# A change to a kernel

A Trainium2 kernel in raw Bass. Each change is traced through the code before it is run; then its result is given, and at the end why.

## The inputs

From the reference program:

~~~python
D_MODEL = 2048
BATCH = 1
SEQ = 256
DEPTH = 1
D_MIX = D_MODEL
D_SSD = D_MIX // 2
SSD_HEAD_DIM = 64
SSD_HEADS = D_SSD // SSD_HEAD_DIM
SSD_GROUPS = 2
SSD_HEADS_PER_GROUP = SSD_HEADS // SSD_GROUPS
SSD_STATE = 128
SSD_CONV = 5
SSD_CHUNK = 128
SSD_CONV_DIM = D_SSD + 2 * SSD_GROUPS * SSD_STATE
D_POOL = D_MIX - D_SSD
POOL_WINDOWS = (2, 4, 8, 16)
POOL_GROUPS = len(POOL_WINDOWS)
POOL_GROUP_DIM = D_POOL // POOL_GROUPS
D_IN_PROJ = D_SSD + SSD_CONV_DIM + 2 * SSD_HEADS + D_POOL
D_FF = 5632
FFN_CONV = 3
D_PLE = 256
EPS = 1e-6
F32 = jnp.float32
DEPTH_2 = 2
N_MIXERS = 2
N_FOX_LAYERS = (DEPTH_2 + 1) // 2
N_RET_LAYERS = DEPTH_2 // 2
FOX_HEAD_DIM = 128
FOX_HEADS = D_MODEL // FOX_HEAD_DIM
FOX_WIDTH = FOX_HEADS * FOX_HEAD_DIM
FOX_BLOCK = 128
FOX_IN_COLS = 4 * FOX_WIDTH + FOX_HEADS
RET_QK_DIM = 256
RET_HEADS = D_MODEL // RET_QK_DIM
RET_V_DIM = 2 * RET_QK_DIM
RET_QK_WIDTH = RET_HEADS * RET_QK_DIM
RET_V_WIDTH = RET_HEADS * RET_V_DIM
RET_CHUNK = 128
def setup_inputs(seed=0):
    out = dict(first_inputs(seed))
    for name, value in second_inputs(seed + 1).items():
        if name != "x":
            out[name + "_2"] = value
    return out
def setup_inputs(seed=0):
    import zlib
    import numpy as np
    out = dict(_drawn_inputs(seed))
    spreads = {}
    factors = {'mix_norm_pre': 2.675,
     'mix_norm_post': 3.727,
     'ssd_conv_b': 3.243,
     'ssd_norm': 5.015,
     'ffn_norm_pre': 3.505,
     'ffn_norm_post': 4.981,
     'ffn_conv_b': 5.13,
     'ple_norm_pre': 8.0,
     'ple_norm_post': 5.334,
     'fox_q_gain_2': 8.0,
     'fox_k_gain_2': 8.0,
     'ssd_d': 4.978}
    for name, (base, spread) in spreads.items():
        noise = np.random.default_rng([zlib.crc32(name.encode()), seed]).standard_normal(out[name].shape)
        drawn = base * np.exp(spread * noise) if base else spread * noise
        out[name] = __import__('jax').numpy.asarray(drawn.astype(out[name].dtype))
    for name, factor in factors.items():
        out[name] = (out[name] * factor).astype(out[name].dtype)
    return out
~~~

## The kernel

This version passes the check below. Parts that the changes do not touch are left out, as marked.

~~~python
import itertools
from collections import namedtuple
from contextlib import ExitStack
import numpy as np
import concourse.bass as bass
from concourse import mybir
F32 = mybir.dt.float32
FR = mybir.dt.float32r
ALU = mybir.AluOpType
ACT = mybir.ActivationFunctionType
AX = mybir.AxisListType.X
T = 256
D = 2048
KT = D // 128
# ... lines 15 to 23 left out
STARTS = [(0, 1), (1, 1), (2, 1), (3, 1), (4, 4), (8, 4), (12, 4)]
# ... lines 25 to 36 left out
for _name, _n in (("ident", 128), ("ones", 128), ("tri_up", 256), ("tri_lo", 256),
# ... lines 38 to 41 left out
def shape_constants():
# ... lines 43 to 51 left out
    parts = {"ident": np.eye(128, dtype=np.float32), "ones": one, "tri_up": np.hstack([up, one]),
# ... lines 53 to 57 left out
    for g, k in enumerate((2, 4, 8, 16)):
# ... lines 59 to 67 left out
Use = namedtuple("Use", "mat col k0 n cols block first last part", defaults=("",))
# ... lines 69 to 81 left out
def layout():
    uses, placed, count = [], [], {"tile": 0, "step": 0}
    def begin(kind, arg, operand, form="turned", cols=256):
        n = 2 if cols >= 256 else 1
        b = Block(kind, arg, operand, form, cols, count["tile"], n)
        count["tile"] += n
        return b
# ... lines 89 to 91 left out
    def late(u, *step):
        place(u, 0, step)
    def use(b, mat, col, k0, n, first=True, last=True):
        uses.append(Use(mat, col, k0, n, b.cols, b, first, last))
        if last:
            place(len(uses) - 1, 1, (b.kind, b))
        return len(uses) - 1
    def block(kind, arg, operand, mat, col, ks, form="turned", cols=256):
        b = begin(kind, arg, operand, form, cols)
        for k0, n in ks:
            u = use(b, mat, col, k0, n, (k0, n) == ks[0], (k0, n) == ks[-1])
        return u
    def side_by_side(*blocks, form="turned", cols=256):
        pair = [begin(kind, arg, operand, form, cols) for kind, arg, operand, _, _ in blocks]
        full = [(k, 1024 // cols) for k in range(0, 16, 1024 // cols)]
        for k in full:
# ... lines 108 to 113 stand in the diff
                placed[i] = (u, 2, v0, seq, step)
    def natural_out(kind, operand, mat, ks, last, ahead=None, lag=LAG, lead=2):
        first, rest = ks[:len(ks) - last], ks[len(ks) - last:]
        pair = []
        for c in range(2):
            b = begin(kind, c, operand, "natural", 512)
            pair.append(b)
            for k in first:
                u = use(b, mat, 512 * c, *k, first=k == ks[0], last=False)
        flush(u)
        for c in range(2):
            for k in rest:
                use(pair[c], mat, 512 * c, *k, first=False, last=k == ks[-1])
        block(kind, 2, operand, mat, 1024, ks, "natural", 512)
        if ahead is None:
            return block(kind, 3, operand, mat, 1536, ks, "natural", 512)
        return skewed(kind, 3, operand, mat, 1536, ks, ahead, lag, lead)
    def paired_out(kind, operand, mat, k, *plans, mixes=()):
        begun = len(uses) - 1
        for c, (start, groups, end) in zip((0, 2), plans):
            pair = [begin(kind, c + j, operand, "natural", 512) for j in range(2)]
            touched = set()
            def plain(j, p):
                first, last = j not in touched, j == 1 and (1, p) == end[-1]
                touched.add(j)
                use(pair[j], mat, 512 * (c + j), k + 2 * p, 2, first, last)
            def part(name, row, col, first, last=False):
                uses.append(Use(mat, 512 * (c + col), row, 1, 1024, pair[0], first, last, name))
# ... lines 142 to 144 left out
            for p, *between in groups:
                first, last, row = p == groups[0][0], p == groups[-1][0], k + 2 * p
                a = part("upper", row, 0, first)
                late(max(a - 7, begun + 2) if k else a - 7, "sums", a)
                part("lower", row + 1, 0, first)
                for piece in between[:1]:
                    plain(*piece)
                part("pair_sums", row, 0, first)
                d = part("full_sums", row, 0, first, last)
# ... lines 154 to 167 left out
    def pairs(*k0):
        return [(k, 2) for k in k0]
    def skewed(kind, arg, operand, mat, col, ks, after, lag=LAG, lead=2):
        b = begin(kind, arg, operand, "skew", 512)
        n = len(ks)
        behind = 0
        for i, k in enumerate(ks):
            u = use(b, mat, col, *k, first=i == 0, last=i == n - 1)
# ... lines 176 to 184 left out
    full = [(k, 4) for k in range(0, 16, 4)]
# ... lines 186 to 197 left out
    xa0 = ("xa", 0)
    for c, col in ((8, 2048), (10, 2304), (0, 1024), (2, 1280), (4, 1536), (6, 1792)):
        e = block("conv", c, xa0, "w_in", col, STARTS if c == 8 else full)
        d, cuts = {8: 5, 10: 3}.get(c, 1), (0, 3, 5)
        late(e + d, "conv_scale", c)
        for i, (lo, hi) in enumerate(zip(cuts, cuts[1:])):
# ... lines 204 to 208 left out
        if c == 0:
            e = block("dt", 0, xa0, "w_in", 2560, [(0, 16)], "stacked", cols=32)
# ... lines 211 to 213 left out
                t = e + (7 if h else 8) + 19 * (h // 2) // 4 + 2 * (h % 2)
                late(t, "decay", h)
                late(t + 1, "decay_args", h)
                late(t + 2, "decay_exp", h)
                late(t + 3, "head_w", h)
                late(t + 5, "head_out", h)
# ... lines 220 to 233 stand in the diff
        if c in (2, 6):
            n = e + (3 if c == 6 else 6)
# ... lines 236 to 244 stand in the diff
                              {(6, 1): [("rms_turn", 0, 0)], (7, 1): [("rms_turn", 0, 1)]})
    late(n + 4, "load_post", 0)
    late(n + 11, "load_x_again")
    m = ends["mix"]
    place(m, 4, ("rms", 0))
    place(m, 4, ("gate_pads",))
# ... lines 251 to 257 left out
    for half in range(2):
        for q in range(11):
# ... lines 260 to 263 left out
            else:
                e = block("gate", f, ("xa", 1), "w_ffn_up", 128 * f, full)
# ... lines 266 to 269 left out
            e = v or block("val", f, ("xa", 1), "w_ffn_up", FF + 128 * f, full)
# ... lines 271 to 285 left out
    for c in range(4):
        u = block("ple", c, ("p",), "w_ple", 512 * c, [(0, 2)], "natural", 512)
    ends["ple"] = u
    late(u + 4, "load_post", 2)
    for i, n in enumerate((2, 2, 3, 4, 5, 6, 7, 8)):
# ... lines 291 to 293 left out
    block("pgate", 2, ("xa", 2), "w_ple_gate", 1024, nat, "natural", 512)
# ... lines 295 to 299 left out
    for g in range(4):
        def gates(i):
            e = block("fgate", (g, i), xa3, "fox_w_in", 3 * D + 512 * g + 128 * i, full)
            late(e + 1, "fgate_silu", g, i)
        def values():
# ... lines 305 to 311 left out
            block("fv", g, xa3, "fox_w_in", 2 * D + 512 * g, nat, "natural", 512)
        def normed(w, col):
            e = block(w, g, xa3, "fox_w_in", col + 512 * g, nat, "natural", 512)
# ... lines 315 to 317 left out
        def heads(e, attend):
            for i, (n, late_by) in enumerate(zip((4, 5, 7, 8), attend)):
# ... lines 320 to 371 left out
    for u, _, _, _, step in sorted(placed, key=lambda p: p[:4]):
# ... lines 373 to 385 left out
    def of(self, *name):
        return self.sem, self.known[name] if self.known else 1
# ... lines 388 to 393 left out
        self.engine, self.passed = engine, {}
    def wait_ge(self, sem, n):
        if n > self.passed.get(sem.name, 0):
            self.engine.wait_ge(sem, n)
            self.passed[sem.name] = n
# ... lines 399 to 421 left out
def block_kernel(nc, a, out):
# ... lines 423 to 427 left out
    with ExitStack() as ctx:
# ... lines 429 to 443 left out
        S1 = sb("S1", [128, 16, T])
# ... lines 445 to 449 left out
        X = sb("X", [128, 1632])
# ... lines 451 to 460 left out
        rows = sb("rows", [128, 2 * T], FR)
        bank = [ctx.enter_context(nc.psum_tensor(f"bank{i}", [128, 512], F32)) for i in range(8)]
# ... lines 463 to 469 left out
        par_in, con_in, counts_in, x_again, p_in, post_in, rows_in, stored = (
            semaphore(n) for n in ("par", "con", "counts", "x_again", "p", "post", "rows", "stored"))
        names = ("piece_tile", "side", "w_high", "w_low", "x_high", "x_low", "squares", "act_evac", "act_val",
                 "vec_evac", "vec_val", "pool_val")
# ... lines 474 to 484 left out
        ident, ones, up, lo = cc("ident"), cc("ones"), cc("tri_up"), cc("tri_lo")
# ... lines 486 to 493 left out
        upads = [[X[:, o + 272 * i:o + 272 * i + 272] for i in range(2)] for o in (544, 0)]
        ubuf = [X[:, 1088 + 272 * i:1088 + 272 * i + 272] for i in range(2)]
        xnat = flat(S2[:, 0:8, :]).rearrange("p (s c) -> p s c", s=2)
# ... lines 497 to 619 left out
        def x_tile(j):
# ... lines 621 to 623 left out
            k0, n = STARTS[i]
# ... lines 625 to 628 left out
        def sync_program(sp, q):
# ... lines 630 to 648 left out
            for u in range(-1, N):
                if u >= 0:
                    load(u + 8)
                for step, *k in at[u]:
                    if step == "start":
                        sp.dma_start(par[:, 0:KT], a["par"][:, 0:KT]).then_inc(pre_in, 16)
                        for i, (k0, n) in enumerate(STARTS):
                            load(i)
                            if i >= JOINED:
                                sp.dma_start(hT[:, k0:k0 + n, :], x_view[:, k0:k0 + n, :]).then_inc(x_in[i], 16)
# ... lines 659 to 661 left out
                    elif step == "load_par":
                        sp.dma_start(con[:, 0:256], a["con"][:, 0:256]).then_inc(con_in, 16)
                        sp.dma_start(par[:, KT:], a["par"][:, KT:]).then_inc(par_in, 16)
                    elif step == "load_con":
                        sp.dma_start(con[:, 256:], a["con"][:, 256:]).then_inc(tables_in, 16)
                    elif step == "load_counts":
                        q.wait_ge(*x_low.of("xa", 0, KT - 1))
# ... lines 669 to 690 left out
                    elif step == "load_p":
                        q.wait_ge(*vec_evac.of("tile", tile_of["mix", 3] + 1))
# ... lines 693 to 714 left out
        def tensor_program(pe, q):
# ... lines 716 to 718 left out
            def piece(u):
# ... lines 720 to 740 left out
                for k in range(s.n):
                    x = operand(b.operand, s.k0 + k)
                    q.wait_ge(*x_low.of(*b.operand, s.k0 + k))
# ... lines 744 to 777 left out
            def combined(u):
# ... lines 779 to 790 left out
                def mixture(v):
                    q.wait_ge(*x_low.of("mixed", s.k0 // 2))
# ... lines 793 to 821 left out
                m.then_inc(*piece_tile.both(*([("tile", n), ("tile", n + 1)] if s.last else []), ("used", u)))
            def halved(u, t):
# ... lines 824 to 826 left out
                for k in range(s.n):
                    x = operand(b.operand, s.k0 + k).rearrange("p (a t) -> p a t", a=2)[:, :, 128 * t:128 * t + 128]
                    q.wait_ge(*x_low.of(*b.operand, s.k0 + k, t))
# ... lines 830 to 856 left out
            def half_piece(u, j):
# ... lines 858 to 864 left out
                for k in range(s.n):
                    x = operand(b.operand, s.k0 + k)
                    q.wait_ge(*x_low.of(*b.operand, s.k0 + k, *([j] if b.kind in ("rv", "fv") else [])))
# ... lines 868 to 874 left out
            def turn_quad(i):
# ... lines 876 to 883 left out
                for n in range(4):
                    m = pe.transpose(B[:, 128 * n:128 * n + 128],
                                     hn[:, t, 512 * c + 128 * n:512 * c + 128 * n + 128], ident)
# ... lines 887 to 890 left out
            for u in range(-1, N):
# ... lines 892 to 896 left out
                if u == HALVED[-1]:
                    for i, v in enumerate(HALVED):
                        halved(v, 1)
                        rms_turn(0, 4 + i)
                for step, *k in at[u]:
# ... lines 902 to 907 left out
                    elif step == "layer_norm" and k[0]:
                        q.wait_ge(rows_in, 32)
                        for c in range(4):
                            q.wait_ge(*(x_low.of("ret", 31), act_evac.of("ret_norm", 7, 0), act_evac.of("ret_norm", 7, 1),
                                        x_low.of("ret", 29))[c])
                            mm(bank[4 + c][:, :], ident, rowb[:, 512 * c:512 * c + 512], True)
# ... lines 914 to 921 left out
                    elif step == "h_row":
                        q.wait_ge(*vec_val.of("h_column", 0))
                        q.wait_ge(*x_low.of("quad", 0, 4))
                        for t in range(2):
                            m = mm(bank[4][:, 128 * t:128 * t + 128], rsn[:, t:t + 1].broadcast_to((128, 128)), ident,
                                   t == 0, t == 1)
                        m.then_inc(*side("h_row"))
                    elif step == "x_row":
                        q.wait_ge(*vec_val.of("rsn"))
                        q.wait_ge(con_in, 16)
                        for t in range(2):
                            m = mm(bank[4][:, 128 * t:128 * t + 128], rsn[:, t:t + 1].broadcast_to((128, 128)), ident,
                                   t == 0, t == 1)
                        m.then_inc(*side("x_row"))
                    elif step == "dt_turn":
                        q.wait_ge(*vec_evac.of("tile", tile_of["dt", 0]))
                        q.wait_ge(con_in, 16)
                        for t in range(2):
                            m = pe.transpose(bank[7][:, 64 * t:64 * t + 64], ev[0:64, 4, 128 * t:128 * t + 128],
                                             ident[0:64, 0:64])
                        m.then_inc(*side("dt_turn"))
                    elif step == "cums":
# ... lines 944 to 955 left out
                        mm(bank[7][0:16, 256:384], d0b, lo[:, 128:256], False, True).then_inc(*side("rows"))
                    elif step == "make_cb":
                        q.wait_ge(*act_evac.of("x_row"))
                        for g in range(2):
                            q.wait_ge(*act_val.of("conv", 8 + g))
                            q.wait_ge(*act_val.of("conv", 10 + g))
                            for s in range(2):
                                m = mm(bank[4 + g][:, 256 * s:256 * s + 256], S1[:, 8 + g, 128 * s:128 * s + 128],
                                       S1[:, 10 + g, :], True, True)
# ... lines 965 to 974 stand in the diff
                        B = bank[4 + h % 2]
                        q.wait_ge(*(act_evac.of("args", h - 2) if h >= 2 else vec_val.of("cb", h, 5)))
                        q.wait_ge(*vec_val.of("rows"))
                        q.wait_ge(*act_val.of("hot"))
                        mm(B[:, :], hot[:, h:h + 1].broadcast_to((128, 128)), rows[:, :], True,
                           True).then_inc(*side("decay", h))
                    elif step == "head_out":
# ... lines 982 to 986 left out
                        q.wait_ge(*act_evac.of("xnat", c))
                        q.wait_ge(*vec_val.of("w", h - 1, 5))
                        q.wait_ge(*vec_val.of("w", h, 5))
                        for t in range(2):
                            for i in range(2):
                                mm(bank[6][64 * i:64 * i + 64, 0:256], xnat[:, t, 64 * (h - 1 + i):64 * (h + i)],
                                   W[i][:, 256 * t:256 * t + 256], t == 0)
                            for i in range(2):
                                m = mm(bank[6][64 * i:64 * i + 64, 128 * t:128 * t + 128],
                                       xnat[:, t, 64 * (h - 1 + i):64 * (h + i)], wt[2 * i + t], False, t == 1)
                        m.then_inc(*side.both(("y", h - 1), ("y", h)))
                    elif step == "z_norm":
                        g, = k
                        q.wait_ge(*(act_evac.of("z_norm", 0) if g else act_evac.of("xnat", 7)))
# ... lines 1001 to 1006 left out
                    elif step == "forget_turn":
                        q.wait_ge(*vec_evac.of("tile", tile_of["forget", 0]))
                        q.wait_ge(*x_low.of("quad", 2, 7))
                        for t in range(2):
                            m = pe.transpose(bank[7][:, 32 * t:32 * t + 32], ev[0:32, 4, 128 * t:128 * t + 128],
                                             ident[0:32, 0:32])
# ... lines 1013 to 1021 left out
                    elif step in ("fq_turn", "fk_turn"):
# ... lines 1023 to 1031 left out
                        for t in range(2):
                            q.wait_ge(*vec_evac.of("tile", tile_of[w, g] + t))
                        for i in range(4):
                            for t in range(2):
                                o = 256 * (i % 2) + 128 * t
                                m = pe.transpose(bank[6 + i // 2][:, o:o + 128], qkn[w][:, t, 128 * i:128 * i + 128], ident)
                            if i % 2:
                                m.then_inc(*side(w + "_turn", g, i // 2))
                    elif step == "scores":
# ... lines 1041 to 1051 left out
                        mm(B[:, 0:384], hot[:, h:h + 1].broadcast_to((128, 128)), rows[:, 0:384], False,
# ... lines 1053 to 1105 left out
        def scalar_program(act, q):
# ... lines 1107 to 1192 left out
            for u in range(-1, N):
                if 0 <= u < N - AHEAD and u not in HELD_BACK:
                    split(u + AHEAD)
                for step, *k in at[u]:
                    if step == "start":
# ... lines 1198 to 1200 left out
                        for i, (k0, n) in enumerate(STARTS):
# ... lines 1202 to 1204 left out
                            for j in range(k0, k0 + n):
                                act.activation(xa[:, j, 0:T], x_tile(j), ACT.Copy,
                                               scale=pc("mix_pre", j)).then_inc(*x_high("xa", 0, j))
                    elif step == "hot":
                        q.wait_ge(con_in, 16)
                        act.activation(rows[:, 0:T], con[:, 0:T], ACT.Copy, scale=0.0)
                        act.activation(rows[:, T:2 * T], con[:, 0:T], ACT.Copy, scale=0.0).then_inc(*act_val("no_rows"))
                        act.activation(hot[0:32, :], ident[0:32, 0:16], ACT.Copy)
                        act.activation(hot[32:64, :], ident[32:64, 32:48], ACT.Copy)
                        act.activation(hot[64:128, :], ident[64:128, 0:16], ACT.Copy).then_inc(*act_val("hot"))
# ... lines 1215 to 1234 left out
                    elif step == "conv_taps" and k[1] == 0:
                        c, _, _ = k
                        q.wait_ge(par_in, 16)
                        for j in range(2):
# ... lines 1239 to 1242 left out
                            act.activation(conv_y(c, j), conv_pad(c, j)[:, 0:T], ACT.Identity, scale=pc("conv_w", 5 * (c + j)),
                                           bias=pc("conv_b", c + j)).then_inc(*act_val("tap", c, j))
                    elif step == "conv_silu":
                        c, = k
                        for j in range(2):
                            q.wait_ge(*vec_val.of("tap", c, j, 4))
                            act.activation(S1[:, c + j, :], conv_y(c, j), ACT.Silu).then_inc(*act_val("conv", c + j))
                    elif step == "dt_turn":
                        logs_of("dt", dtv, 64)
                    elif step == "cums":
                        q.wait_ge(*side.of("rows"))
                        act.activation(rowf, bank[7][0:16, :], ACT.Copy).then_inc(*act_evac("rows"))
                        q.wait_ge(*act_evac.now())
                        q.wait_ge(*act_val.of("no_rows"))
                        act.activation(rows[0:16, :], rowf, ACT.Copy).then_inc(*act_val("rows"))
                    elif step == "xnat":
# ... lines 1259 to 1265 stand in the diff
                        q.wait_ge(*side.of("decay", h))
                        q.wait_ge(*vec_val.of("sums"))
                        if h >= 2:
                            q.wait_ge(*vec_val.of("w", h - 2, 3))
                        for first, last, src, n in ((0, 256, 0, h), (256, 384, 128, 32 + h), (384, 512, 256, 16 + h),
                                                    (512, 768, 256, 48 + h)):
                            m = act.activation(E[h % 2][:, first:last], bank[4 + h % 2][:, src:src + last - first],
# ... lines 1273 to 1278 left out
                    elif step == "pool_split":
                        g, = k
                        for j in range(2):
                            q.wait_ge(*pool_val.of("pool", g, j, "y"))
                            if g >= 2:
                                q.wait_ge(*piece_tile.of("tile", tile_of["pool_out", g - 2] + 1))
                            act.activation(xt(16 + 2 * (g % 2) + j)[:, 0:T], pool_y(g, j),
                                           ACT.Copy).then_inc(*x_high("pin", g, j))
                    elif step == "pool_out_split":
                        g, = k
                        for j in range(2):
                            q.wait_ge(*vec_evac.of("tile", tile_of["pool_out", g] + j))
# ... lines 1291 to 1297 left out
                    elif step == "z_square":
                        c, = k
                        for i in (c, c + 1):
# ... lines 1301 to 1303 left out
                            act.activation(sq[:, i % 2, :], S1[:, i, :], ACT.Square).then_inc(*squares("z", i))
# ... lines 1305 to 1311 left out
                    elif step == "z_split":
                        for i in (k[0], k[0] + 1):
                            q.wait_ge(*vec_val.of("z_normed", i))
                            act.activation(xb[:, i, 0:T], S1[:, i, :], ACT.Copy).then_inc(*x_high("xb", i))
# ... lines 1316 to 1334 left out
                    elif step == "fold":
# ... lines 1336 to 1344 left out
                        act.activation(folded(kind, c, 0, 0), bank[5][:, :], ACT.Copy).then_inc(*act_evac("first", kind, c))
# ... lines 1346 to 1352 left out
                    elif step == "down1":
# ... lines 1354 to 1356 left out
                        for t in range(2):
                            q.wait_ge(*vec_evac.of("tile", k[0].tile + t))
# ... lines 1359 to 1444 left out
                    elif step == "fgate_silu":
                        g, i = k
                        for j in range(2):
                            q.wait_ge(*vec_evac.of("tile", tile_of["fgate", (g, i)] + j))
# ... lines 1449 to 1452 left out
                    elif step == "forget_sums":
                        q.wait_ge(*vec_val.of("forget_row"))
                        act.activation(rows[0:16, 0:128], rowf[:, 0:128], ACT.Copy)
                        act.activation(rows[0:16, 128:384], rowf[:, 0:T], ACT.Copy).then_inc(*act_val("forget_rows"))
# ... lines 1457 to 1572 left out
        def vector_program(dve, q):
# ... lines 1574 to 1582 left out
            def add_halves(o, b):
                return dve.tensor_reduce(o, halves(b), AX, ALU.add)
# ... lines 1585 to 1609 left out
            def add_out(l, t, c, n):
# ... lines 1611 to 1613 left out
                m.then_inc(*vec_evac("tile", n))
                q.wait_ge(*vec_evac.now())
# ... lines 1616 to 1668 left out
            def grow(r, i):
# ... lines 1670 to 1676 left out
                q.wait_ge(*(vec_val.of("weighted", r, t, c) if r else vec_evac.of("tile", tile_of["mix", c] + t)))
                stt((hn if r == 2 else hx)[:, t, cols], sn[:, t, cols], fr[:, t:t + 1], hx[:, t, cols], ALU.mult,
                    ALU.add).then_inc(*vec_val("grown", r, i))
            def rms_low(r, i):
# ... lines 1681 to 1683 left out
                def names(js, last):
                    return ([("quad", r, i)] if last else []) + [("xa", r + 1, j, t) for j in js] + (
# ... lines 1686 to 1704 left out
            def conv_add(b):
                c = b.arg
                for j in range(2):
                    n = b.tile + j
                    q.wait_ge(*pool_val.of("pads"))
                    if c not in (8, 10):
# ... lines 1711 to 1716 stand in the diff
                    n = b.tile + j
                    q.wait_ge(*(pool_val.of("z_gate", c - 4 + j) if c >= 4 else x_low.of("pin", 2 + c // 2, j)))
                    q.wait_ge(*piece_tile.of("tile", n))
                    add_halves(z_y(c, j), bank[n % 4]).then_inc(*vec_evac("tile", n))
                    if c == 6:
                        q.wait_ge(*act_evac.of("x_row"))
                        q.wait_ge(*vec_evac.now())
                        tt(z_y(c, j), z_y(c, j), rs[:, :], ALU.mult).then_inc(*vec_val("z_scale", c + j))
            for u in range(-1, N):
# ... lines 1726 to 1732 stand in the diff
                for step, *k in at[u]:
                    if step == "start":
                        dve.memset(eps6, 1e-6)
                        dve.memset(eps128, 128e-6)
                        dve.memset(eps5, 1e-5).then_inc(*vec_val("eps"))
                        dve.memset(rs[:, :], 0.0).then_inc(*vec_val("zeros"))
                        for i, (k0, n) in enumerate(STARTS):
                            split(i)
                            for j in range(k0, k0 + n):
# ... lines 1742 to 1757 left out
                    elif step == "conv_taps":
                        c, first, last = k
                        for i in range(max(first, 1), last):
                            for j in range(2):
                                p, y = conv_pad(c, j), conv_y(c, j)
                                q.wait_ge(*(vec_val.of("tap", c, j, i - 1) if i > 1 else act_val.of("tap", c, j)))
                                stt(y, p[:, i:i + T], pc("conv_w", 5 * (c + j) + i), y, ALU.mult,
                                    ALU.add).then_inc(*vec_val("tap", c, j, i))
                    elif step == "dt":
                        n = k[0].tile
                        q.wait_ge(*piece_tile.of("tile", n))
                        add_halves(ev[0:64, 4, :], bank[n % 4][0:64, :]).then_inc(*vec_evac("tile", n))
# ... lines 1770 to 1786 left out
                    elif step == "cums":
                        q.wait_ge(*side.of("sums"))
                        dve.tensor_copy(A, bank[6][:, 0:64]).then_inc(*vec_val("sums"))
                        q.wait_ge(*act_val.of("rows"))
                        tt(rows[32:48, :], rowf, f32(rows[0:16, :]), ALU.subtract).then_inc(*vec_val("rows"))
                    elif step == "mask_cb":
                        q.wait_ge(*side.of("cb"))
                        q.wait_ge(tables_in, 16)
                        for g in range(2):
                            for n, (src, mask) in enumerate(((0, up[:, 0:128]), (128, None), (384, up[:, 0:128]),
# ... lines 1797 to 1814 left out
                            ALU.mult).then_inc(*vec_val("w", h, 2))
                        stt(t1, e_[:, 256:384], dtv[:, 32 + h:33 + h], c[:, 256:384], ALU.mult,
                            ALU.mult).then_inc(*vec_val.both(("w", h, 3), ("w", h, 5)))
                    elif step == "head_out":
                        h, = k
                        if h % 2:
                            c = h // 2
# ... lines 1822 to 1834 stand in the diff
                            x = xt(16 + 2 * (g % 2) + j)
                            q.wait_ge(*x_high.of("pin", g, j))
                            tt(x[:, T:2 * T], pool_y(g, j), f32(x[:, 0:T]), ALU.subtract).then_inc(*x_low("pin", g, j))
                    elif step == "pool_out":
                        g = k[0].arg
                        for j in range(2):
                            n = k[0].tile + j
# ... lines 1842 to 1844 left out
                                q.wait_ge(*side.of("dt_turn"))
                            q.wait_ge(*piece_tile.of("tile", n))
                            add_halves(ev[:, 4 + j, :], bank[n % 4]).then_inc(*vec_evac("tile", n))
                    elif step == "pool_out_split":
                        g, = k
                        for j in range(2):
                            i = 8 + 2 * g + j
# ... lines 1852 to 1859 stand in the diff
                        dve.reciprocal(rs2[:, :], rs2[:, :]).then_inc(*vec_val("z_root", g))
                    elif step == "z_split":
                        first, = k
                        q.wait_ge(*vec_val.of("z_root", first // 4))
                        for i in (first, first + 1):
                            stt(S1[:, i, :], S1[:, i, :], pc("ssd_norm", i), rs2[:, :], ALU.mult,
                                ALU.mult).then_inc(*vec_val("z_normed", i))
                        for i in (first, first + 1):
                            q.wait_ge(*x_high.of("xb", i))
                            tt(xb[:, i, T:2 * T], S1[:, i, :], f32(xb[:, i, 0:T]), ALU.subtract).then_inc(*x_low("xb", i))
                    elif step == "mix" and k[0].arg < 3:
                        c = k[0].arg
                        q.wait_ge(*x_high.of("xb", 7))
                        for t in range(2):
                            n = k[0].tile + t
                            q.wait_ge(*squares.of("ss", 0, t, c))
                            weigh(0, t, c, bank[n % 4][:, :]).then_inc(*vec_evac("tile", n))
                    elif step == "rms":
                        r, = k
                        if r == 0:
                            n = tile_of["mix", 3]
                            rms_sum(0, 0)
                            weigh(0, 0, 3, bank[n % 4][:, :]).then_inc(*vec_evac("tile", n))
# ... lines 1883 to 1888 left out
                            weigh(0, 1, 3, bank[(n + 1) % 4][:, :]).then_inc(*vec_evac("tile", n + 1))
# ... lines 1890 to 1940 left out
                    elif step == "gate":
                        for j in range(2):
# ... lines 1943 to 1945 left out
                            add_halves(gpad[f % 4][:, 1:257], bank[n % 4]).then_inc(*vec_evac("tile", n))
# ... lines 1947 to 1962 left out
                    elif step == "val":
                        for j in range(2):
# ... lines 1965 to 1970 left out
                            add_halves(vbuf[f % 4], bank[n % 4]).then_inc(*vec_evac("tile", n))
# ... lines 1972 to 1981 left out
                    elif step == "fold":
                        kind, c, d = k
                        x = [[folded(kind, c, t, j) for j in range(2)] for t in range(2)]
                        q.wait_ge(*act_evac.of("first", kind, c))
# ... lines 1986 to 1994 left out
                    elif step == "down0" and 0 in IN_PAIRS:
                        c = k[0].arg
                        q.wait_ge(*vec_val.of("folded", "down0", c - c % 2))
                        for t in range(2):
# ... lines 1999 to 2001 left out
                            if t and c % 2 == 0:
                                tt(x, bank[n % 4][:, :], x, ALU.subtract).then_inc(*vec_evac("tile", n))
                            else:
                                tt(x, x, bank[n % 4][:, :], ALU.add).then_inc(*vec_evac("tile", n))
# ... lines 2006 to 2010 left out
                    elif step == "down1":
                        c = k[0].arg
                        for t in range(2):
# ... lines 2014 to 2019 left out
                            tt(x, x, bank[n % 4][:, :], ALU.add).then_inc(*vec_evac("tile", n))
# ... lines 2021 to 2031 left out
                    elif step == "forget":
                        n = k[0].tile
                        q.wait_ge(*piece_tile.of("tile", n))
                        add_halves(ev[0:32, 4, :], bank[n % 4][0:32, :]).then_inc(*vec_evac("tile", n))
# ... lines 2036 to 2053 left out
                    elif step == "fgate":
                        g, i = k[0].arg
                        for j in range(2):
# ... lines 2057 to 2059 left out
                            add_halves(ev[:, i + j, :], bank[n % 4]).then_inc(*vec_evac("tile", n))
# ... lines 2061 to 2067 left out
                    elif step in ("fq_norm", "fk_norm"):
# ... lines 2069 to 2072 left out
                        for t in range(2):
# ... lines 2074 to 2078 left out
                            tt(qkn[w][:, t, :].rearrange("p (h c) -> p h c", h=4),
                               bank[n % 4][:, :].rearrange("p (h c) -> p h c", h=4), f,
                               ALU.mult).then_inc(*vec_evac("tile", n))
# ... lines 2082 to 2119 left out
                    elif step == "layer_norm":
# ... lines 2121 to 2151 left out
                        else:
# ... lines 2153 to 2163 left out
                            ts(diagonal, ident, ln_b[:, 1:2], None, ALU.mult).then_inc(*vec_val("diagonal"))
# ... lines 2165 to 2178 left out
                    elif step in ("rq", "rk"):
                        h = k[0].arg
                        for j in range(2):
# ... lines 2182 to 2184 left out
                            add_halves(ev[:, e, :], bank[n % 4]).then_inc(*vec_evac("tile", n))
                    elif step in ("rq_turn", "rk_turn"):
# ... lines 2187 to 2193 left out
                        q.wait_ge(*vec_evac.of("tile", tile_of["r" + w, h] + 1))
# ... lines 2195 to 2238 left out
                    elif step == "ret_out0":
                        c = k[0].arg
                        for t in range(2):
# ... lines 2242 to 2244 left out
                            stt(sn[:, t, 512 * c:512 * c + 512], hn[:, t, 512 * c:512 * c + 512], ALPHA, bank[n % 4][:, :],
                                ALU.mult, ALU.add).then_inc(*vec_evac("tile", n))
        def pool_program(pool, q):
# ... lines 2248 to 2254 left out
            for u in range(-1, N):
                for step, *k in at[u]:
                    if step == "start":
                        pool.memset(X[:, 0:1632], 0.0).then_inc(*pool_val("pads"))
                    elif step == "conv_scale":
                        c, = k
                        q.wait_ge(*act_evac.of("x_row"))
                        for j in range(2):
                            p = conv_pad(c, j)[:, 2:258]
                            q.wait_ge(*vec_evac.of("tile", tile_of["conv", c] + j))
                            tt(p, p, rs[:, :], ALU.mult).then_inc(*pool_val("conv_scale", c + j))
                    elif step == "pool":
# ... lines 2267 to 2269 left out
                        for j in range(2):
                            p, y = upads[g % 2][j], pool_y(g, j)
                            q.wait_ge(*vec_evac.of("tile", k[0].tile + j))
# ... lines 2273 to 2283 left out
                            q.wait_ge(*(x_low.of("pin", g - 2, j) if g >= 2 else act_val.of("conv", 4 + 2 * g + j)))
# ... lines 2285 to 2287 left out
                    elif step == "z" and k[0].arg < 6:
                        c = k[0].arg
                        for j in range(2):
                            y = z_y(c, j)
                            q.wait_ge(*vec_evac.of("tile", k[0].tile + j))
                            tt(y, y, rs[:, :], ALU.mult).then_inc(*pool_val("z_scale", c + j))
                    elif step == "z_gate":
                        c, = k
                        for j in range(2):
                            q.wait_ge(*vec_val.of("y", c + j))
                            q.wait_ge(*act_val.of("z", c + j))
                            tt(S1[:, c + j, :], S1[:, c + j, :], z_y(c, j), ALU.mult).then_inc(*pool_val("z_gate", c + j))
# ... lines 2300 to 2308 left out
                    elif step == "gate_scale":
                        f, = k
                        q.wait_ge(*act_evac.of("h_row"))
                        for j in range(2):
                            p = gpad[(f + j) % 4][:, 1:257]
                            q.wait_ge(*vec_evac.of("tile", tile_of["gate", f] + j))
                            tt(p, p, rs[:, :], ALU.mult).then_inc(*pool_val("gate_scale", f + j))
                    elif step == "val_scale":
                        f, = k
                        q.wait_ge(*act_evac.of("h_row"))
                        for j in range(2):
                            v = vbuf[(f + j) % 4]
                            q.wait_ge(*vec_evac.of("tile", tile_of["val", f] + j))
# ... lines 2322 to 2346 left out
                    elif step == "sums":
                        a, = k
                        pair, full = sums[uses[a].block.kind, uses[a].block.arg]
# ... lines 2350 to 2352 left out
                        if uses[a].first:
                            q.wait_ge(*(x_low.of("ff", 21 if uses[a].block.arg else 0) if uses[a].block.kind == "down0"
# ... lines 2355 to 2361 left out
                        tt(full[:, 0:512], pair[:, 0:512], low[:, 512:1024], ALU.add).then_inc(*pool_val("sum", a, 3))
                        q.wait_ge(*pool_val.now())
                        tt(full[:, 512:1024], full[:, 0:512], low[:, 0:512], ALU.add).then_inc(*pool_val("sum", a, 4))
# ... lines 2365 to 2384 left out
                    elif step in ("rq", "rk"):
# ... lines 2386 to 2390 left out
                        q.wait_ge(*vec_evac.of("tile", k[0].tile + 1))
# ... lines 2392 to 2453 left out
~~~

## The check

Each version is built for the chip and then run in the instruction-level simulator with its race detector on. The run must end, and the outputs must be finite and agree with the reference within bounds. A version can fail by a data race, a semaphore race, a deadlock, NaN or inf, wrong values, a read of memory that it has not written, or a refusal by the build. The simulator fills memory that was never written with NaN and refuses most reads of bytes that still belong to an earlier tile.

## Change 1, to the kernel above

~~~diff
--- before.py
+++ after.py
@@ -108,6 +108,13 @@
             for b, (_, _, _, mat, col) in zip(pair, blocks):
                 u = use(b, mat, col, *k, first=k == full[0], last=k == full[-1])
         return [u - 1, u]
+    def around(outer, inner):
+        b, c = (begin(*o[:3]) for o in (outer, inner))
+        for i, (k0, n) in enumerate(full):
+            u = use(b, *outer[3:], k0, n, first=i == 0, last=k0 + n == KT)
+            if i == 0:
+                v = use(c, *inner[3:], 0, 2)
+        return u, v
     def flush(u):
         for i, (v, phase, v0, seq, step) in enumerate(placed):
             if v > u:
@@ -220,14 +227,23 @@
         if c < 8:
             for j in range(2):
                 late(e + (8 if c == 0 else 6) + j, "xnat", c + j)
+    def pool_out(g):
+        return "pool_out", g, ("pin", g), f"pool{g}", 0
     for g in range(4):
-        e = block("pool", g, xa0, "w_in", 2592 + 256 * g, full)
+        pool = "pool", g, xa0, "w_in", 2592 + 256 * g
+        if g == 3:
+            e, v = around(pool, pool_out(0))
+            late(v + 1, "pool_out_split", 0)
+        else:
+            e = block(*pool, full)
         late(e + 6, "pool_split", g)
-        if g > 1:
-            e = block("pool_out", g - 2, ("pin", g - 2), f"pool{g - 2}", 0, [(0, 2)])
-            late(e + 1, "pool_out_split", g - 2)
     for c in (0, 2, 4, 6):
-        e = block("z", c, xa0, "w_in", 128 * c, full)
+        z = "z", c, xa0, "w_in", 128 * c
+        if c < 6:
+            e, v = around(z, pool_out(1 + c // 2))
+            late(v + 1, "pool_out_split", 1 + c // 2)
+        else:
+            e = block(*z, full)
         late(e + 1, "z_silu", c)
         late(e + 2, "z_gate", c)
         late(e + (2 if c == 6 else 3), "z_square", c)
@@ -236,9 +252,6 @@
             late(n, "z_norm", c // 4)
             late(n + 1, "z_split", 4 * (c // 4))
             late(n + 2, "z_split", 4 * (c // 4) + 2)
-        if c < 4:
-            e = block("pool_out", 2 + c // 2, ("pin", 2 + c // 2), f"pool{2 + c // 2}", 0, [(0, 2)])
-            late(e + 1, "pool_out_split", 2 + c // 2)
     ends = {"in": len(uses) - 1}
     n = len(uses)
     ends["mix"] = natural_out("mix", ("xb",), "w_out", pairs(8, 10, 12, 14, 0, 2, 4, 6), 2,
@@ -965,10 +978,11 @@
                         m.then_inc(*side("cb"))
                     elif step == "xnat":
                         c, = k
-                        q.wait_ge(*(act_evac.of("xnat", c - 1) if c else act_evac.of("rows")))
+                        q.wait_ge(*(act_evac.of("xnat", c - 2) if c > 1 else act_evac.of("rows")))
                         q.wait_ge(*act_val.of("conv", c))
+                        o = 256 * (c % 2)
                         for s in range(2):
-                            m = pe.transpose(bank[7][:, 128 * s:128 * s + 128], S1[:, c, 128 * s:128 * s + 128], ident)
+                            m = pe.transpose(bank[7][:, o + 128 * s:o + 128 * s + 128], S1[:, c, 128 * s:128 * s + 128], ident)
                         m.then_inc(*side("xnat", c))
                     elif step == "decay":
                         h, = k
@@ -1259,7 +1273,7 @@
                         c, = k
                         q.wait_ge(*side.of("xnat", c))
                         act.activation(xnat[:, :, 128 * c:128 * c + 128],
-                                       bank[7][:, 0:256].rearrange("p (s t) -> p s t", s=2),
+                                       bank[7][:, 256 * (c % 2):256 * (c % 2) + 256].rearrange("p (s t) -> p s t", s=2),
                                        ACT.Copy).then_inc(*act_evac("xnat", c))
                     elif step == "decay_args":
                         h, = k
@@ -1711,6 +1725,13 @@
                         q.wait_ge(*vec_val.of("tap", c - 2 if c else 8, j, 4))
                     q.wait_ge(*piece_tile.of("tile", n))
                     add_halves(conv_pad(c, j)[:, 2:258], bank[n % 4]).then_inc(*vec_evac("tile", n))
+            def pool_add(b):
+                g = b.arg
+                for j in range(2):
+                    n = b.tile + j
+                    q.wait_ge(*(pool_val.of("pool", g - 2, j, "y") if g >= 2 else vec_val.of("tap", 6 if g else 10, j, 4)))
+                    q.wait_ge(*piece_tile.of("tile", n))
+                    add_halves(upads[g % 2][j][:, 8:264], bank[n % 4]).then_inc(*vec_evac("tile", n))
             def z_add(b):
                 c = b.arg
                 for j in range(2):
@@ -1726,7 +1747,9 @@
                 for step, *k in at[u]:
                     if step == "conv" and k[0].arg in (0, 2):
                         conv_add(k[0])
-                    elif step == "z" and k[0].arg == 0:
+                    elif step == "pool":
+                        pool_add(k[0])
+                    elif step == "z":
                         z_add(k[0])
                 if 0 <= u < N - AHEAD and u not in HELD_BACK:
                     split(u + AHEAD)
@@ -1822,13 +1845,6 @@
                             q.wait_ge(*side.of("y", h))
                             stt(S1[:, c, :], S1[:, c, :], pc("ssd_d", c), bank[6][:, 0:T], ALU.mult,
                                 ALU.add).then_inc(*vec_val("y", c))
-                    elif step == "pool":
-                        g = k[0].arg
-                        for j in range(2):
-                            n = k[0].tile + j
-                            q.wait_ge(*(pool_val.of("pool", g - 2, j, "y") if g >= 2 else vec_val.of("tap", 6 if g else 10, j, 4)))
-                            q.wait_ge(*piece_tile.of("tile", n))
-                            add_halves(upads[g % 2][j][:, 8:264], bank[n % 4]).then_inc(*vec_evac("tile", n))
                     elif step == "pool_split":
                         g, = k
                         for j in range(2):
@@ -1852,8 +1868,6 @@
                             q.wait_ge(*x_high.of("xb", i))
                             stt(xb[:, i, T:2 * T], ev[:, 4 + j, :], pc("pool_scale", 2 * g + j), f32(xb[:, i, 0:T]),
                                 ALU.mult, ALU.subtract).then_inc(*x_low("xb", i))
-                    elif step == "z" and k[0].arg:
-                        z_add(k[0])
                     elif step == "z_norm":
                         g, = k
                         q.wait_ge(*act_evac.of("z_norm", g))
~~~

### Trace

1. Hunks in order.
 - `around(outer, inner)`: two blocks begun together (tiles n, n+1 and n+2, n+3). The inner piece (k 0, two k-steps) follows the first outer piece.
 - Pool/z loops: pool_out 0 goes inside pool 3; pool_out 1, 2, 3 go inside z 0, 2, 4. The old `g > 1` and `c < 4` placements disappear.
 - PE `xnat`: waits on evacuation c-2 instead of c-1, and writes bank 7 at columns `256 * (c % 2)`.
 - ACT `xnat`: reads the matching half of bank 7.
 - DVE: new `pool_add`. Pool and all z evacuations run before `split(u + AHEAD)`, and the two old branches go.

2. Does `around` form legal uses? `begin(*o[:3])` takes kind, arg, operand, and `outer[3:]` gives mat and col. `full` is k0 = 0, 4, 8, 12 with n = 4: first at i = 0, last at 12+4 = KT. The inner call becomes `use(c, "pool0", 0, 0, 2)` with default first and last true, equal to the old `[(0, 2)]`. The operands match the old ones.

3. Indices, with e0 = last piece of pool 0. Old ends: pool1 +4, pool2 +8, pool_out0 +9, pool3 +13, pool_out1 +14, z0 +18, pool_out2 +19, z2 +23, pool_out3 +24, z4 +28, z6 +32. New: pool3 pieces +9, 11, 12, 13 with pool_out0 at +10. z0 uses +14, 16, 17, 18 with pool_out1 at +15. z2 ends +23 with pool_out2 at +20. z4 ends +28 with pool_out3 at +25, and z6 ends +32. Outer ends and the total are unchanged.

4. Are the pool_out operands ready? pool_split g is late by 6: pin 0 at +6 (used +10), pin 1 at +10 (used +15), pin 2 at +14 (used +20), pin 3 at +19 (used +25). The slot `xt(16 + 2 * (g % 2) + j)` is reused by pin 2 at +14, behind `piece_tile.of("tile", tile_of["pool_out", g - 2] + 1)` for the pool_out at +10. Pin 3 at +19 waits on the one at +15. No cycle arises, since each producer step precedes its consumer.

5. PSUM banks `n % 4`. With p the first tile of pool 3 (two banks): pool_out0 p+2, p+3; z0 p+4, p+5; pool_out1 p+6, p+7; z2 p+8. Reuse at distance four pairs z0 with pool 3 (evacuated at +13, z0 starts +14) and pool_out1 with pool_out0. The outer and inner groups sit in different banks, so the interleaved first flags clear nothing of each other. The wait in `piece` is in left-out lines. The evacuations are counted by name, so the inner tiles finishing before the outer ones needs no numeric order.

6. `ev[:, 4 + j, :]` is shared by successive pool_outs, now five pieces apart. The DVE split of g waits on `x_high.of("xb", i)`, set by the ACT read, before the next DVE write at v+5. The first use has the `side.of("dt_turn")` wait printed near it.

7. Could moving `pool_add` and `z_add` ahead of split and of the other steps of that u deadlock? pool_add 2 (+8) waits for Pool's work of pool 0, whose step is at +0; pool_add 3 (+12 or later) waits on pool 1's. z_add 0 (+18) waits on x_low pin 2 (+14), z_add 2 (+23) on pin 3 (+19). z_add 4 (+28) waits on z_gate 0, 1, placed at +20; z_add 6 (+32) on z_gate 2, 3, placed at +25. The gate for z2 needs y 2, 3: head 7 is put at dt+28, which is e0+12. All are steps of earlier u. The waits in `pool_add` are letter for letter those of the removed branch, and `z_add` keeps its own.

8. xnat, first trips. `late(e + (8 if c == 0 else 6) + j, "xnat", c + j)` puts xnat 0 at step s and xnat 1 at s+1. PE xnat 0 waits for evac "rows", writes bank 7 columns 0:256 and increments side. ACT waits for that and reads `bank[7][:, 0:256]`. PE xnat 1 now waits only on evac "rows" and `act_val.of("conv", 1)`, already past, then writes columns 256:512 of bank 7. The bytes are disjoint, so no overwriting occurs.

9. Is anything keeping ACT's read of xnat 0 apart from PE's write of xnat 1? The old wait on `act_evac.of("xnat", c - 1)` did that and is gone. Both accesses cover all 128 partitions of bank 7. The Trainium skill's PSUM page says two engines on one bank and quadrant at once collide, even at disjoint columns, and advises guarding by bank rather than by address. The same-bank halves therefore give no double buffering.

10. Might another wait on PE order them? Between them stand piece work, which takes weight splits that ACT issues `AHEAD` pieces early, and decay 1; AHEAD's value is in left-out lines. With AHEAD of two or more, those splits precede ACT's xnat 0 on its queue, so they bring no order. In the middle, xnat 3 waits on evac xnat 1 while ACT may be reading xnat 2. Decay waits may order some pairs, yet pair 0, 1 comes before the first decay can help: decay 0 waits for cb and `hot`, not for xnat. At the last pair, xnat 7 waits on evac 5 with the read of 6 possibly running. PE xnat 1 is issued about one piece after xnat 0, while ACT has its own split and the 256-column copy, so actual overlap is plausible.

11. Does this kernel elsewhere treat a bank as exclusive? DVE in "mix" waits `squares.of("ss", 0, t, c)` before `weigh` reads the bank, and decay h waits on args h-2 before touching bank 4 + h % 2. That is consistent with whole-bank ordering, though it proves nothing about the detector.

12. Remaining xnat points. Values: c and c-2 share a half, and the wait on c-2 protects it. "rows" evacuation covers bank 7 columns 256:512 before xnat 1 writes there.

13. Weighing. The scheduling rewrite closes on indices, banks and named waits. The remaining fault is bank 7: PE writes one half while ACT may read the other, with no printed wait between them. The forecast is a PSUM bank conflict reported as a data race, first at xnat 1 against the evacuation of xnat 0. The doubt is whether the check judges by bank or only by bytes.

Verdict before the run: it fails with a data race (chance of passing: 27 in 100).

### Result

The version failed with a data race.

~~~text
PsumBankConflict: PSUM bank conflict (core 0): Activation READ(bank7) and the earlier PE WRITE(bank7) both use PSUM bank 7, partitions 0-31, and nothing orders them: the earlier instruction is PE instruction #380 and engine Activation is only synchronized with PE instructions through #361.
Prior Instruction I-2211 :  PE Matmult out=[dt.float32@bank7_set+384:[[512, 128], [1, 128]]] in=[dt.float32@con_set:[[1536, 128], [1, 128]], dt.float32@S1_set+384:[[4096, 128], [1, 128]]] start_tensor_calc=True stop_tensor_calc=True is_transpose=True tile_size=(128, 128) tile_position=(0, 0)  update:S[s_side]++1
Current Instruction I-15049 : ACT Activation wait:S[s_side]>=7 out=[dt.float32@S2_set:[[4096, 128], [1024, 2], [1, 128]]] in=[dt.float32@bank7_set:[[512, 128], [1, 256]], 0, 1, 0] func=ActivationFunctionType.Copy  update:S[s_act_evac]++1
~~~

## Trying a fix

Step 9 found it: PE #380 writes xnat 1 at `bank7_set+384` while Activation, waiting for `s_side>=7`, reads columns 0:256 for xnat 0, synchronized only through #361. The PE must again wait for evacuation `c - 1`; disjoint halves of bank 7 cannot replace that order.

~~~diff
--- before.py
+++ after.py
@@ -979,5 +979,5 @@
                     elif step == "xnat":
                         c, = k
-                        q.wait_ge(*(act_evac.of("xnat", c - 2) if c > 1 else act_evac.of("rows")))
+                        q.wait_ge(*(act_evac.of("xnat", c - 1) if c else act_evac.of("rows")))
                         q.wait_ge(*act_val.of("conv", c))
                         o = 256 * (c % 2)
~~~

Each xnat transpose now follows the Activation read of the previous one, so all eight pairs share bank 7 in turn; the alternating columns stay and agree on both engines. The wait stood in the passing kernel and the xnat placements are unchanged, so no new cycle is expected. The remaining risk is a fault in the interleaved pool and z blocks, whose bank reuse rests partly on left-out waits, that this conflict hid. Chance of passing: 86 in 100.

The patched version passed the check.

The run confirms that restoring the wait on evacuation `c - 1` clears the reported conflict and that no second fault appears; the patched version was not run on a chip. The patch cures the fault. It gives up the overlap of one `xnat` transpose with the previous evacuation, so the alternating halves now buy nothing, and it keeps the `around` placements. Another bank could replace the wait only where its own users allow it.

## Why change 1 failed

The deciding rule is that accesses of two different engines to PSUM must be ordered by bank and quadrant. The message applies it, and the Trainium skill's PSUM page states it even for disjoint columns. Before the change, `act_evac.of("xnat", c - 1)` let PE start `xnat` c only after ACT had read c-1.

By that page a chip is exposed too: an overlap raises `PSUM_COLLISION` and can corrupt the read. Whether the two overlap in time on a chip was not run.

The trace in hindsight. The forecast was right, by the right cause. Steps 8 and 9 decided it, and both hold.

Step 10 rested partly on left-out lines, as AHEAD's value and the splits are not printed. The message settles its question for `xnat` 0 and 1, which nothing orders. It also settles step 13's doubt, since the check judges by bank and not by bytes. The later pairs in step 10, 2 with 3 and 6 with 7, are not named by the message; the same missing wait makes them likely, not run. The patched version keeps the `around` rescheduling and the column halves, so steps 2 to 7 agree with its pass.

To carry over. When a change double-buffers PSUM by splitting one bank into column halves and relaxes the wait from c-1 to c-2, check that one engine's write of one half is still ordered against another engine's read of the other half. Between two different engines, bank and quadrant decide the conflict, not bytes.
